# A change to a kernel

A Trainium2 kernel in raw Bass. Each change is traced through the code before it is run; then its result is given, and at the end why.

## The inputs

From the reference program:

~~~python
D_MODEL = 1024
BATCH = 1
SEQ = 256
DEPTH = 1
GRID_W = 64
CTX_LEN = 256
NA_HEADS = 8
NA_HEAD_DIM = 64
NA_WIDTH = NA_HEADS * NA_HEAD_DIM
NA_KH = 8
NA_KW = 16
DN_HEADS = 8
DN_DK = 64
DN_DV = 64
DN_QK_W = DN_HEADS * DN_DK
DN_WIDTH = DN_HEADS * DN_DV
DN_CONV_W = 2 * DN_QK_W + DN_WIDTH
DN_CHUNK = 64
CONV_K = 3
ROPE_BASE = 10000.0
EPS = 1e-6
PROJ_WIDTH = 4 * NA_WIDTH + DN_CONV_W + DN_WIDTH + 4 * DN_HEADS + 2 * D_MODEL
DEPTH_2 = 2
CHUNK = 64
SGU_GROUPS = 4
SGU_GROUP_DIM = 64
SGU_WIDTH = SGU_GROUPS * SGU_GROUP_DIM
SGU_BLOCK = 128
RET_HEADS = 4
RET_KDIM = 64
RET_VDIM = 64
POOL_WINDOWS = (2, 4, 8, 16)
POOL_GROUP_DIM = 64
POOL_WIDTH = 4 * POOL_GROUP_DIM
MLA_HEADS = 4
MLA_Q_RANK = 256
MLA_KV_RANK = 128
MLA_NOPE_DIM = 64
MLA_ROPE_DIM = 32
MLA_V_DIM = 64
Q_BLOCK = 128
N_BRANCH = 4
BRANCH_WIDTH = 256
D_FF = 2816
PLE_DIM = 256
ALPHA = (2 * DEPTH_2) ** 0.25
BETA = (8 * DEPTH_2) ** -0.25
LN_EPS = 1e-5
RMS_EPS = 1e-6
GN_EPS = 1e-5
IN_COLS = sum(IN_SIZES)
def setup_inputs(seed=0):
    out = dict(first_inputs(seed))
    for name, value in second_inputs(seed + 1).items():
        if name != "x":
            out[name + "_2"] = value
    return out
def setup_inputs(seed=0):
    import zlib
    import numpy as np
    out = dict(_drawn_inputs(seed))
    spreads = {}
    factors = {'ctx': 4.095,
     'mod_b': 8.0,
     'norm_w': 8.0,
     'na_q_norm': 8.0,
     'na_k_norm': 8.0,
     'na_rpb': 8.0,
     'dn_A_log': 2.939,
     'dn_norm_w': 8.0,
     'sgu_ln_g_2': 8.0,
     'sgu_ln_b_2': 8.0,
     'sgu_b_2': 3.332,
     'pool_scale_2': 5.162,
     'mla_q_norm_2': 8.0,
     'mla_kv_norm_2': 8.0}
    for name, (base, spread) in spreads.items():
        noise = np.random.default_rng([zlib.crc32(name.encode()), seed]).standard_normal(out[name].shape)
        drawn = base * np.exp(spread * noise) if base else spread * noise
        out[name] = jnp.asarray(drawn.astype(out[name].dtype))
    for name, factor in factors.items():
        out[name] = (out[name] * factor).astype(out[name].dtype)
    return out
~~~

## The kernel

This version passes the check below. Parts that the changes do not touch are left out, as marked.

~~~python
import concourse.bass as bass
from concourse import mybir
from contextlib import ExitStack
import numpy as np
P = 128
T = 256
D = 1024
KD = D // P
LAYERS = 2
FF = 2816
FK = FF // P
FB = FF // 256
H1, HD = 8, 64
RING = 4
SLOT = 4 * 512
# ... lines 16 to 24 left out
for _name, _width in [("level_f", 2 * P), ("level_b", 2 * P), ("block", 8), ("unit", 64), ("na_mask", 64), ("cos", 2 * 32), ("sin", 2 * 32)]:
# ... lines 26 to 60 left out
def build(nc, stream, const, const_2, par1, par2, ln_params, rpb_bands, x_in, ctx_in, positions, out):
# ... lines 62 to 68 left out
    with ctx:
        def sb(name, cols, dt=f32):
            return ctx.enter_context(nc.sbuf_tensor(name, [P, cols], dt))
        sems = {}
        def S(name):
            if name not in sems:
                sems[name] = ctx.enter_context(nc.semaphore(name))
            return sems[name]
# ... lines 77 to 110 left out
        def K(name, a=0, b=None):
            at, width = CONST[name] if name in CONST else CONST_2[name]
            return cst[:, at + a:at + (width if b is None else b)]
# ... lines 114 to 116 left out
        ident = K("ident")
# ... lines 118 to 137 left out
        U = [Z, Z + 8192]
        gm = [carve(u, 8, P) for u in U]
        Bm = [carve(u + 1024, 8, P) for u in U]
        Xi = [carve(u + 2048, 8, P) for u in U]
        Xt = [carve(u + 3072, 8, P) for u in U]
# ... lines 143 to 149 left out
        Lt = [[ring[:, s % RING * SLOT + 1024 * d:s % RING * SLOT + 1024 * d + 1024]
# ... lines 151 to 158 left out
        Xp = spare(1600, 256)
        xtmp = spare(1856, 256)
        Xc = [spare(2112 + 128 * d, 128).rearrange("p (h c) -> p h c", c=16) for d in range(2)]
# ... lines 162 to 195 left out
        on = tiny(2, 8)
# ... lines 197 to 265 left out
        def changing(x, d, lev):
            v = x.rearrange("p h (g x s) -> p h g x s", x=2, s=2 ** lev)
# ... lines 268 to 277 left out
        def moved(eng, name):
            b, use = groups[name]
            eng.wait_ge(empty[b], use + 1)
        def summed(eng, name):
            b, use = groups[name]
            eng.wait_ge(full[b], use + 1)
# ... lines 284 to 292 left out
        block = ctx.enter_context(nc.Block())
        @block.tensor
        def _(pe):
# ... lines 296 to 311 left out
            def owe(ins, sem=None):
                if sem is not None:
                    ins.then_inc(sem, 1)
                elif state["owed"]:
# ... lines 316 to 412 left out
                for t in range(4):
                    tr(o[:, t * P:(t + 1) * P], cact[:, c % 2, t * P:(t + 1) * P], sem if t == 3 else None)
            for blk in range(3):
                w, done = chunks(KD, keep=True)
                for j in range(4):
                    c = blk * 4 + j
                    o, sem = open_bank(("dn", c))
                    for k in range(KD):
                        if c == 0:
                            moved(pe, ("xnT", k))
                        mm(o, w(k)[:, j * P:(j + 1) * P], hT[:, k, :], k == 0, k == KD - 1,
                           sem if k == KD - 1 else None)
                    if c >= 1:
                        dn_transpose(c - 1)
                done()
            w, done = chunks(KD, 32)
            o, sem = open_bank("ba")
            for t in range(4):
                for k in range(KD):
                    mm(o[:, t * 32:(t + 1) * 32], hT[:, k, t * P:(t + 1) * P], w(k), k == 0, k == KD - 1,
                       sem if t == 3 and k == KD - 1 else None)
            done("ba")
            dn_transpose(11)
            split_gemm("naq", hT_hi, hT_lo, [0, 1], KD)
            split_gemm("nak", hT_hi, hT_lo, [0, 1, 2, 3], KD)
            split_gemm("nav", hT_hi, hT_lo, [0, 1, 2, 3], KD)
            split_gemm("naz", hT_hi, hT_lo, [0, 1], KD)
            split_gemm("dnz", hT_hi, hT_lo, [0, 1], KD)
            for b in range(4):
                split_gemm(f"g1_{b}", hT_hi, hT_lo, [0, 1], KD)
            pe.wait_ge(S("qk_ready"), 1)
            for t in range(4):
                o, sem = open_bank(("dkT", t))
                for p in range(4):
                    tr(o[:, p * P:(p + 1) * P], dntok[:, t, 512 + p * P:512 + (p + 1) * P], sem if p == 3 else None)
            for t in range(2):
                o, sem = open_bank(("dqT", t))
                for p in range(4):
                    tr(o[:, p * P:(p + 1) * P], dntok[:, t, p * P:(p + 1) * P], sem if p == 3 else None)
            pe.wait_ge(S("g_ready"), 1)
            o, sem = open_bank("gc")
            gc = o[:, 0:192].rearrange("p (t n) -> p t n", n=48)
            for n, (m, d) in enumerate([("upper_incl", 0), ("lower_incl", 1), ("lower", 0), ("upper", 1),
                                        ("ones", 0), ("ones", 1)]):
                mm(gc[:, :, n * 8:n * 8 + 8], K(m), lg[:, :, d * 8:d * 8 + 8], sem=sem if n == 5 else None)
            def two(name, n, d, body, parity=False):
                for half in range(2):
                    o, sem = open_bank((name, n, d, half))
                    for i in range(4):
                        body(2 * i + half if parity else 4 * half + i, o[:, i * P:(i + 1) * P], sem if i == 3 else None)
            def decays(n):
                for d in range(2):
                    u = 2 * n + d
                    pe.wait_ge(S("gm"), u + 1)
                    incl = K("upper_incl") if d == 0 else K("lower_incl")
                    two("Et", n, d, lambda h, o, sem: mm(o, gm[d][:, h, :], incl, sem=sem))
                    pe.wait_ge(S("kb"), u + 1)
                    o, sem = open_bank(("kbT", n, d))
                    for p in range(4):
                        tr(o[:, p * P:(p + 1) * P], kb[d][:, p * P:(p + 1) * P], sem if p == 3 else None)
            def key_products(n):
                for d in range(2):
                    t = ORDER[d][n]
                    moved(pe, ("kbT", n, d))
                    def kk(h, o, sem):
                        r = slice(64 * (h % 2), 64 * (h % 2) + 64)
                        mm(o, dkT[r, h // 2, t * P:(t + 1) * P], kbT[d][r, h // 2, :], sem=sem)
                    two("KK", n, d, kk, True)
            def level(n, lev):
                for d in range(2):
                    pe.wait_ge(S("Bt"), 4 * n + 2 * (lev - 4) + d + 1)
                    if lev == 4:
                        moved(pe, ("X1", n, d, 0))
                        moved(pe, ("X1", n, d, 1))
                    else:
                        moved(pe, ("Z4", n, d))
                    o, sem = open_bank((f"Y{lev}", n, d))
                    for h in range(8):
                        mm(o[:, h * 64:(h + 1) * 64].rearrange("p (g s) -> p g s", s=2 ** lev), Bm[d][:, h, :],
                           changing(Xi[d], d, lev)[:, h, :, :], sem=sem if h == 7 else None)
                for d in range(2):
                    moved(pe, (f"Y{lev}", n, d))
                    if lev == 5:
                        moved(pe, ("XT4", n, d, 0))
                        moved(pe, ("XT4", n, d, 1))
                    o, sem = open_bank((f"Z{lev}", n, d))
                    for h in range(8):
                        mm(o[:, h * 64:(h + 1) * 64], Xt[d][:, h, :], Yl[d][:, h * 64:(h + 1) * 64],
                           sem=sem if h == 7 else None)
                for d in range(2):
                    moved(pe, (f"Z{lev}", n, d))
                    two(f"XT{lev}", n, d, lambda h, o, sem: tr(o, Xi[d][:, h, :], sem))
            def last_level(n):
                for d in range(2):
                    a, c = early[d], late[d]
                    moved(pe, ("Z5", n, d))
                    o, sem = open_bank(("Y6", n, d))
                    for h in range(8):
                        mm(o[c, h * 64:(h + 1) * 64], Lt[n % 2][d][a, h, c], Xi[d][a, h, a], sem=sem if h == 7 else None)
                for d in range(2):
                    a, c = early[d], late[d]
                    moved(pe, ("Y6", n, d))
                    moved(pe, ("XT5", n, d, 0))
                    moved(pe, ("XT5", n, d, 1))
                    o, sem = open_bank(("Z6", n, d))
                    for h in range(8):
                        mm(o[a, h * 64:(h + 1) * 64], Yl[d][c, h * 64:(h + 1) * 64], Xt[d][c, h, c],
                           sem=sem if h == 7 else None)
            def state_products(n):
                for d in range(2):
                    t = ORDER[d][n]
                    if n:
                        moved(pe, ("SU", n - 1, d))
                        o, sem = open_bank(("KS", n, d))
                        for p in range(4):
                            mm(o[:, p * P:(p + 1) * P], dkT[:, p, t * P:(t + 1) * P], sblk[:, d, p, :],
                               sem=sem if p == 3 else None)
                if n == 2:
                    moved(pe, ("dqT", 0))
                    moved(pe, ("dqT", 1))
                for d in range(2):
                    t = ORDER[d][n]
                    if t < 2:
                        o, sem = open_bank(("QS", n, d))
                        for p in range(4):
                            mm(o[:, p * P:(p + 1) * P], dqT[:, p, t * P:(t + 1) * P], sblk[:, d, p, :],
                               sem=sem if p == 3 else None)
                for d in range(2):
                    t = ORDER[d][n]
                    if t < 2:
                        def kq(h, o, sem):
                            r = slice(64 * (h % 2), 64 * (h % 2) + 64)
                            mm(o, dkT[r, h // 2, t * P:(t + 1) * P], dqT[r, h // 2, t * P:(t + 1) * P], sem=sem)
                        two("KQ", n, d, kq, True)
            for t in range(4):
                moved(pe, ("dkT", t))
            decays(0)
            key_products(0)
            for n in range(4):
                for d in range(2):
                    pe.wait_ge(S("X16"), 2 * n + d + 1)
                    two("X1", n, d, lambda h, o, sem: tr(o, (Xi if d else Xt)[d][:, h, :], sem))
# ... lines 555 to 572 left out
                for d in range(2):
                    pe.wait_ge(S("R"), 2 * n + d + 1)
                    moved(pe, ("Z6", n, d))
                    o, sem = open_bank(("VN", n, d))
                    for h in range(8):
                        mm(o[:, h * 64:(h + 1) * 64], Xt[d][:, h, :], Rr[d][:, h * 64:(h + 1) * 64],
                           sem=sem if h == 7 else None)
                for d in range(2):
                    t = ORDER[d][n]
                    moved(pe, ("VN", n, d))
# ... lines 583 to 632 left out
            def merged_features(half):
                to_features("m1T", lambda t, k: m1[:, t, k * P:(k + 1) * P], "m1", None, (2 * half, 2 * half + 1))
# ... lines 635 to 640 left out
            for i in range(16):
                if i == 2:
                    pe.wait_ge(S("gdiag"), 2)
                    for half in range(2):
                        o, sem = open_bank(("gbc", half))
                        mm(o, K("ones"), m1[:, half, 0:512], sem=sem)
# ... lines 647 to 661 left out
            for half in range(2):
                for q in range(2):
                    moved(pe, ("m1T", 2 * half + q))
                for cb in range(2):
                    w, done = chunks(4)
                    for k in range(4):
                        for t, (o, sem) in enumerate(outs[cb]):
                            mm(o, m1T[:, 4 * half + k, t * P:(t + 1) * P], w(k), half == 0 and k == 0,
                               half == 1 and k == 3, sem if half == 1 and k == 3 else None)
                    done((f"wo1_{cb}", 1) if half else None)
                    if half == 0 and cb == 0:
# ... lines 673 to 694 left out
            for L in range(LAYERS):
# ... lines 696 to 722 left out
                for q in range(2):
                    o, sem = open_bank((f"pl{L}", q))
                    for i in range(2):
                        g = 2 * q + i
                        pm = K("pool_mean", g * 384, (g + 1) * 384)
# ... lines 728 to 826 left out
                x_features(2)
                for cb in range(2):
                    split_gemm((f"pg{L}", cb), xT_hi, xT_lo, [0, 1], KD, pairs=None if cb else f"xT{L}2")
                pe.wait_ge(S(f"pT_lo{L}"), 1)
                source = split_chunks()
                for cb in range(2):
                    split_gemm((f"pp{L}", cb), pT_hi, pT_lo, [0, 1], 2, 512, source, 2 * cb)
                source[1](((f"pp{L}", 1), 1))
                ffn(L, 2)
            assert state["slot"] == SLOTS_1 + LAYERS * SLOTS_L, state
            for t, s in enumerate(BIAS_SLOTS):
                slot_free[s] = S("nmx"), 8 * t + 8
        @block.sync
        def _(sp):
            sp.dma_start(pr1[:, :], par1).then_inc(S("par_first_in"), 16)
            for s in range(SLOTS_1 + LAYERS * SLOTS_L):
                if s >= RING:
                    freed(sp, s - RING)
                if s in LT_SLOTS:
                    for d in range(2):
                        summed(sp, ("Y6", 3, d))
                if s in BIAS_SLOTS:
                    t = BIAS_SLOTS.index(s)
                    for r in range(2):
                        row = 2 * t + r
                        sp.dma_start(bias[t][64 * r:64 * r + 64, :, :], rpb_bands[:, :, (3 - row) * 64:(7 - row) * 64])\
                          .then_inc(S("bias_in"), 16)
                    continue
                sp.dma_start(ring[:, (s % RING) * SLOT:(s % RING + 1) * SLOT],
                             stream[s - len([x for x in BIAS_SLOTS if x < s]), :, :])\
                  .then_inc(S(f"slot{s % RING}_loaded"), 16)
        @block.gpsimd
        def _(pool):
            pool.dma_start(xtok, x_in.rearrange("(t p) f -> p t f", p=P)).then_inc(S("x_in"), 16)
            pool.dma_start(ctxtok, ctx_in.rearrange("(t p) f -> p t f", p=P)).then_inc(S("ctx_in"), 16)
            pool.dma_start(cst[:, 0:CONST_FIRST], const).then_inc(S("const_in"), 16)
            pool.dma_start(pos_i[:, :], positions).then_inc(S("pos_in"), 16)
            parted = [0]
            def part(upto):
                while parted[0] < min(upto, SPLIT_1):
                    j = parted[0]
                    s = SPLIT_SLOTS[j] % RING
                    for i in range(2):
                        pool.wait_ge(S("w_hi_done"), 2 * j + i + 1)
                        at = i * SLOT // 2, (i + 1) * SLOT // 2
                        hi, lo = parts(j)
                        nc.gpsimd.tensor_tensor(lo[:, at[0]:at[1]], ring[:, s * SLOT + at[0]:s * SLOT + at[1]],
                                                hi[:, at[0]:at[1]].bitcast(f32), ALU.subtract)\
                            .then_inc(S("w_lo_first"), 1)
                    parted[0] += 1
            part(SPLIT_1)
            pool.wait_ge(S("const_in"), 16)
            mul = lambda o, a, b: nc.gpsimd.tensor_tensor(o, a, b, ALU.mult)
            pool.wait_ge(S("g_ready"), 1)
            pool.wait_ge(S("qk_ready"), 1)
            pool.wait_ge(S("beta"), 1)
            summed(pool, ("g1_3", 1))
            def keys(t):
                return dntok[:, t, 512:1024].rearrange("p (h e) -> p h e", e=64)
            def scaled(n):
                for d in range(2):
                    t = ORDER[d][n]
                    if n:
                        for half in range(2):
                            summed(pool, ("Et", n - 1, d, half))
                        summed(pool, ("kbT", n - 1, d))
                    mask = K("lower") if d == 0 else K("upper")
                    mul(gm[d][:, :, :], lg[:, t, d * 8:d * 8 + 8].unsqueeze(2).to_broadcast([P, 8, P]),
# ... lines 895 to 901 stand in the diff
                    scaled(n + 1)
                for d in range(2):
                    t = ORDER[d][n]
                    if t < 2:
                        for half in range(2):
                            moved(pool, ("KK", n, d, half))
                        incl = K("upper_incl") if d == 0 else K("lower_incl")
                        mul(Et[n % 2][d], Et[n % 2][d], incl.unsqueeze(1).to_broadcast([P, 8, P])).then_inc(S("Etm"), 1)
                for d in range(2):
                    t = ORDER[d][n]
                    if n < 3:
                        if n:
                            summed(pool, ("SU", n - 1, d))
                        mul(kdec[d].rearrange("p (h e) -> p h e", e=64), keys(t),
                            egc[:, t, 16 + d * 8:24 + d * 8].unsqueeze(2).to_broadcast([P, 8, 64]))\
                            .then_inc(S("kdec"), 1)
                if n == 0:
                    pool.wait_ge(S("bias_in"), 16 * 4)
                    for t in range(2):
# ... lines 921 to 926 stand in the diff
            for L in range(LAYERS):
                if L:
                    pool.wait_ge(S(f"x{L}0_tok"), 2)
                else:
                    pool.wait_ge(S("x00"), 4)
                    pool.dma_start(cst[:, CONST_COMMON:CONST_COLS], const_2).then_inc(S("const2_in"), 16)
                pool.dma_start(pr2, par2[L, :, :]).then_inc(S(f"par{L}_in"), 16)
                ln_load(L, 1)
                for which in (1, 2):
                    pool.wait_ge(S(f"x{L}{which}_tok"), 2)
                    ln_load(L, which + 1)
        @block.scalar
        def _(act):
            chain = [0]
            def note(ins):
                chain[0] += 1
                ins.then_inc(S("act_chain"), 1)
            def link(ins):
                note(ins)
                act.wait_ge(S("act_chain"), chain[0])
            A = nc.scalar.activation
            def copy(o, i):
                return A(o, i, ACT.Copy)
            def by128(ps):
                return ps.rearrange("p (a b) -> p a b", b=P)
            def evacuate(name, o, view=None):
                ps, free = take(act, name)
                copy(o, ps if view is None else view(ps)).then_inc(free, 1)
            act.wait_ge(S("par_first_in"), 16)
            A(silu_c[:, :, :], P1("c").rearrange("p (k c) -> p k c", c=2), ACT.Silu).then_inc(S("silu_c"), 1)
            act.wait_ge(S("x_in"), 16)
            act.wait_ge(S("ctx_in"), 16)
            for t in range(4):
                src = xtok[:, t, :] if t < 2 else ctxtok[:, t - 2, :]
                link(A(sq[:, t, :], src, ACT.Square, accum_out=ss1[:, t:t + 1]))
            act.wait_ge(S("eps"), 3)
            A(rs1[:, 0:4], ss1[:, 0:4], ACT.Sqrt, bias=eps6, scale=1.0 / D).then_inc(S("rs1"), 1)
            act.wait_ge(S("modv"), 1)
            for k in range(KD):
                ps, free = take(act, ("xnT", k))
                for i in range(2):
                    ins = A(hT[:, k, i * T:(i + 1) * T], ps[:, i * T:(i + 1) * T], ACT.Identity,
                            bias=modv[:, k, i:i + 1], scale=hscale[:, k, i:i + 1])
                    if i == 1:
                        ins.then_inc(free, 1)
            act.wait_ge(S("pads"), 2)
            def to_tokens(c):
                evacuate(("dnt", c), dntok[:, :, c * P:(c + 1) * P], by128)
            headed = [0]
            def head(upto):
                while headed[0] < upto:
                    j = headed[0]
                    slot = SPLIT_SLOTS[j]
                    loaded(act, slot)
                    if j >= HALVES:
                        freed(act, SPLIT_SLOTS[j - HALVES])
                    for i in range(2):
                        at = (slot % RING) * SLOT + i * SLOT // 2
                        copy(parts(j)[0][:, i * SLOT // 2:(i + 1) * SLOT // 2], ring[:, at:at + SLOT // 2])\
                            .then_inc(S("w_hi_done"), 1)
                    headed[0] += 1
            for c in range(13):
                if c < 12:
                    if c >= 2:
                        act.wait_ge(S("conv"), c - 1)
                    evacuate(("dn", c), raw[:, c % 2, :, 1:257], lambda ps: ps.rearrange("p (s t) -> p s t", s=2))
                if c >= 1:
                    act.wait_ge(S("conv"), c)
                    if c >= 3:
                        summed(act, ("dnt", c - 3))
# ... lines 997 to 1041 left out
            def decays(n):
                for d in range(2):
                    if n > 1 and ORDER[d][n - 2] < 2:
                        summed(act, ("PO", n - 2, d))
                    for half in range(2):
                        ps, free = take(act, ("Et", n, d, half))
                        A(Et[n % 2][d][:, 4 * half:4 * half + 4, :], by128(ps), ACT.Exp).then_inc(free, 1)
                    evacuate(("kbT", n, d), kbT[d], by128)
            def level(n, lev):
                for d in range(2):
                    evacuate((f"Y{lev}", n, d), Yl[d])
                for d in range(2):
                    for half in range(2):
                        evacuate((f"XT{lev}", n, d, half), Xt[d][:, 4 * half:4 * half + 4, :], by128)
            decays(0)
            for n in range(4):
                for d in range(2):
                    for half in range(2):
                        evacuate(("X1", n, d, half), (Xt if d else Xi)[d][:, 4 * half:4 * half + 4, :], by128)
# ... lines 1061 to 1072 left out
                for d in range(2):
                    ps, free = take(act, ("Z6", n, d))
                    A(Xt[d][early[d], :, late[d]], ps[early[d], :].rearrange("p (h e) -> p h e", e=64), ACT.Copy,
                      scale=-1.0).then_inc(free, 1)
                for d in range(2):
                    evacuate(("VN", n, d), Vn[d])
# ... lines 1079 to 1081 left out
            for i in range(18):
                if i == 16:
                    o1_features((2, 3))
                if i >= 2:
                    if i >= 5:
                        summed(act, ("nao", i - 5))
# ... lines 1088 to 1092 left out
                if i == 4:
                    for half in range(2):
                        evacuate(("gbc", half), gate_bc[:, half * 512:(half + 1) * 512])
# ... lines 1096 to 1133 left out
            for L in range(LAYERS):
# ... lines 1135 to 1224 left out
                def probs(h):
                    if h >= 2:
                        summed(act, (f"mo{L}", h - 2))
# ... lines 1228 to 1255 left out
        @block.vector
        def _(dve):
            chain = [0]
            def note(ins):
                chain[0] += 1
                ins.then_inc(S("dve_chain"), 1)
            def link(ins):
                note(ins)
                dve.wait_ge(S("dve_chain"), chain[0])
            V_ = nc.vector
            def mul(o, a, b):
                return V_.tensor_tensor(o, a, b, ALU.mult)
# ... lines 1268 to 1273 left out
            def wide(v, e):
                return v.unsqueeze(2).to_broadcast([v.shape[0], v.shape[1], e])
            def over(v, n):
                return v.unsqueeze(1).to_broadcast([v.shape[0], n, v.shape[1]])
# ... lines 1278 to 1280 left out
            note(V_.memset(sblk, 0.0))
# ... lines 1282 to 1286 left out
            for t in range(2):
                link(V_.tensor_scalar(ang[:, t, :], K("inv_freq"), posf[:, t:t + 1], None, ALU.mult))
# ... lines 1289 to 1315 left out
            summed(dve, "ba")
# ... lines 1317 to 1321 left out
            add(zz, pv[:, :, 16:32], over(P1("dt_bias"), 4)).then_inc(free, 1)
# ... lines 1323 to 1326 left out
            for t in range(4):
                link(mul(sq[:, t, :], dntok[:, t, 0:1024], dntok[:, t, 0:1024]))
                note(V_.tensor_reduce(hn[:, t, :], heads(sq[:, t, :]), AX, ALU.add))
            dve.wait_ge(S("dve_chain"), chain[0])
            V_.tensor_scalar(hn, hn, 0.0, None, ALU.add).then_inc(S("hn"), 1)
            moved(dve, ("nak", 3))
            for j in range(6):
                src = naq[:, j, :] if j < 2 else nak[:, j - 2, :]
                link(mul(sq[:, j % 4, 0:512], src, src))
                note(V_.tensor_reduce(nan_[:, j, :], heads(sq[:, j % 4, 0:512]), AX, ALU.add))
            dve.wait_ge(S("dve_chain"), chain[0])
# ... lines 1338 to 1345 left out
            for t in range(2):
# ... lines 1347 to 1349 left out
                cos = K("cos", t * 32, t * 32 + 32).rearrange("p (g e) -> p g e", e=16).unsqueeze(1).to_broadcast([P, 16, 2, 16])
                sin = K("sin", t * 32, t * 32 + 32).rearrange("p (g e) -> p g e", e=16).unsqueeze(1).to_broadcast([P, 16, 2, 16])
                a, b = v[:, :, :, 0, :], v[:, :, :, 1, :]
                note(mul(tmp[0], a, cos))
                note(mul(tmp[1], b, sin))
                note(mul(tmp[2], b, cos))
                link(mul(tmp[3], a, sin))
                note(sub(a, tmp[0], tmp[1]))
                ins = add(b, tmp[2], tmp[3])
                if t:
                    ins.then_inc(S("qk_ready"), 1)
            dve.wait_ge(S("ez"), 2)
            V_.tensor_scalar(az, ez, 1.0, None, ALU.add).then_inc(S("e1"), 1)
            dve.wait_ge(S("e1"), 1)
            dve.wait_ge(S("ln1p"), 1)
            link(V_.tensor_scalar(az, az, -1.0, None, ALU.add))
            link(mul(t16, t16, ez))
            link(V_.tensor_scalar(lg, az, 0.0, None, ALU.is_equal))
            link(add(az, az, lg))
            link(mul(lg, lg, ez))
            link(V_.reciprocal(az, az))
            link(mul(t16, t16, az))
            link(add(t16, t16, lg))
            link(V_.scalar_tensor_tensor(t16, zz, 0.0, t16, ALU.max, ALU.add))
            link(V_.tensor_scalar(alog, alog, -1.0, None, ALU.mult))
            mul(lg, t16, over(alog, 4)).then_inc(S("g_ready"), 1)
            for j in range(6):
                dst = naq[:, j, :] if j < 2 else nak[:, j - 2, :]
                link(mul(heads(dst), heads(dst), wide(nan2[:, j, :], 64)))
                ins = mul(heads(dst), heads(dst), over(P1("q_norm" if j < 2 else "k_norm"), 8))
                ins.then_inc(S("na_norm"), 1)
            dve.wait_ge(S("na_norm"), 6)
            V_.tensor_scalar(nmx[:, 0:2], rs1[:, 0:2], 0.0, None, ALU.mult).then_inc(S("na_ready"), 1)
            def halves(name, n, d, body, parity=False):
                for half in range(2):
                    ps, free = take(dve, (name, n, d, half))
                    body(slice(half, 8, 2) if parity else slice(4 * half, 4 * half + 4), ps.rearrange("p (a b) -> p a b", b=P)).then_inc(free, 1)
            def lower(n):
                for d in range(2):
                    for half in range(2):
                        moved(dve, ("Et", n, d, half))
                    halves("KK", n, d, lambda h, ps: mul(Lt[n % 2][d][:, h, :], ps, Et[n % 2][d][:, h, :]), True)
            def invert(n):
                for d in range(2):
                    for half in range(2):
                        moved(dve, ("KK", n, d, half))
                    for q in range(4):
                        r = slice(32 * q, 32 * q + 32)
                        note(V_.transpose(Lp[d][r, 0:256].rearrange("p (a x) -> p a x", x=32),
                                          Lt[n % 2][d][r, :, r].rearrange("p h (a c) -> p a h c", c=4)))
                x4 = Xp.rearrange("p (g j c) -> p g j c", j=16, c=4)
                note(V_.tensor_copy(x4, K("unit").rearrange("p (j c) -> p j c", c=4).unsqueeze(1)
                                    .to_broadcast([P, 4, 16, 4])))
                dve.wait_ge(S("dve_chain"), chain[0])
                u5 = Uf.rearrange("p (d b j i) -> p d b j i", d=2, b=2, i=16)
                for d in range(2):
                    diagonal = Lp[d].rearrange("p (b x) -> p b x", x=144)[:, :, 0:128]\
                        .rearrange("p b (a r) -> p b a r", r=32)[:, :, :, 0:16]
                    for c in range(4):
                        if d:
                            o = u5[:, d, :, :, :].rearrange("p b (a c) i -> p b a c i", c=4)[:, :, :, c, :]
                        else:
                            o = u5[:, d, :, :, :].rearrange("p b j (a c) -> p b a j c", c=4)[:, :, :, :, c]
                        note(V_.stream_shuffle(o, diagonal, [x // 4 * 4 + c for x in range(32)]))
                dve.wait_ge(S("dve_chain"), chain[0])
                u4 = Uf.rearrange("p (g j i) -> p g j i", j=16, i=16)
                for i in range(15, 0, -1):
                    c = i // 4
                    tmp = xtmp[:, 0:16 * i].rearrange("p (g j c) -> p g j c", g=4, c=4)[:, :, :, c:4]
                    link(mul(tmp, u4[:, :, 0:i, i].unsqueeze(3).to_broadcast([P, 4, i, 4 - c]),
# ... lines 1420 to 1441 stand in the diff
                    ps, free = take(dve, (f"Z{lev}", n, d))
                    x = changing(Xi[d], d, lev)
# ... lines 1444 to 1450 stand in the diff
                if n < 3:
                    lower(n + 1)
                for d in range(2):
                    t = ORDER[d][n]
                    v = heads(dntok[:, t, 1024:1536])
                    R = heads(Rr[d])
                    bt = wide(beta[:, t, d * 8:d * 8 + 8], 64)
                    cum = wide(egc[:, t, d * 8:d * 8 + 8], 64)
                    if n:
                        ps, free = take(dve, ("KS", n, d))
                        mul(R, heads(ps), cum).then_inc(free, 1)
                        moved(dve, ("KS", n, d))
                        link(sub(R, v, R))
                        mul(R, R, bt).then_inc(S("R"), 1)
                    else:
                        mul(R, v, bt).then_inc(S("R"), 1)
                for d in range(2):
                    t = ORDER[d][n]
                    cum = wide(egc[:, t, d * 8:d * 8 + 8], 64)
                    if t < 2:
                        ps, free = take(dve, ("QS", n, d))
                        if n == 2:
                            mul(heads(odn[:, t, :]), heads(ps), cum).then_inc(free, 1)
                        else:
                            mul(heads(dtmp), heads(ps), cum).then_inc(free, 1)
                            moved(dve, ("QS", n, d))
                            link(add(odn[:, t, :], odn[:, t, :], dtmp))
                for d in range(2):
                    if ORDER[d][n] < 2:
                        dve.wait_ge(S("Etm"), 2 * (n - 2) + d + 1)
                        halves("KQ", n, d, lambda h, ps: mul(Et[n % 2][d][:, h, :], Et[n % 2][d][:, h, :], ps), True)
# ... lines 1482 to 1488 stand in the diff
                        whole = egc[:, t, 32 + 8 * d:40 + 8 * d].rearrange("p (a x) -> p a x", x=2)
                        ps, free = take(dve, ("SU", n, d))
                        pv = ps.rearrange("p (a b) -> p a b", b=P)
                        for x in range(2):
                            r = slice(64 * x, 64 * x + 64)
                            s = sblk[r, d, :, 64 * x:64 * x + 64]
                            if n:
                                link(mul(s, s, wide(whole[r, :, x], 64)))
                                ins = add(s, s, pv[r, :, 64 * x:64 * x + 64])
                            else:
                                ins = V_.tensor_copy(s, pv[r, :, 64 * x:64 * x + 64])
                            if x:
                                ins.then_inc(free, 1)
                    if t < 2:
                        if n == 2:
                            moved(dve, ("QS", n, d))
                        ps, free = take(dve, ("PO", n, d))
                        add(odn[:, t, :], odn[:, t, :], ps).then_inc(free, 1)
                        moved(dve, ("PO", n, d))
            sq2 = mtmp
            first = lambda cb: slice(cb * 512, (cb + 1) * 512)
            def gated(br, cb, t):
                ps, free = take(dve, (f"u{br}{cb}", t))
                gt = gates1[:, t, br * 1024 + cb * 512:br * 1024 + (cb + 1) * 512]
                o = m1[:, t, first(cb)]
                if br == 1:
                    mul(o, ps, gt).then_inc(free, 1)
                else:
                    mul(mtmp[:, 0:512], ps, gt).then_inc(free, 1)
                    moved(dve, (f"u0{cb}", t))
                    moved(dve, (f"u1{cb}", t))
                    add(o, o, mtmp[:, 0:512]).then_inc(S("m1"), 1)
                    dve.wait_ge(S("m1"), 2 * cb + t + 1)
            def attended(t):
                mul(ona[:, t, :], ona[:, t, :], naz[:, t, :]).then_inc(S("ona_out"), 1)
            dve.wait_ge(S("bias"), 2)
            for i in range(20):
                if i < 16:
                    t, h = divmod(i, 8)
                    b, use = groups[("nas", i)]
                    summed(dve, ("nas", i))
                    ps = bank(b)
                    link(add(ps[:, 0:T], ps[:, 0:T], bias[t][:, h, :]))
                    V_.tensor_reduce(nmx[:, i:i + 1], ps, AX, ALU.max, negate=True).then_inc(S("nmx"), 1)
                if i >= 4:
                    t, h = divmod(i - 4, 8)
                    moved(dve, ("nas", i - 4))
                    link(V_.reciprocal(rinv[:, i - 4:i - 3], rsum[:, i - 4:i - 3]))
                    ps, free = take(dve, ("nao", i - 4))
                    V_.tensor_scalar(ona[:, t, h * 64:(h + 1) * 64], ps[:, 0:64], rinv[:, i - 4:i - 3], None, ALU.mult)\
                        .then_inc(free, 1)
                if i == 1:
                    for half in range(2):
                        gcol = modv[:, 16 + 4 * half:20 + 4 * half, 0]
                        mul(m1[:, half, 0:512].rearrange("p (a b) -> p a b", b=P), over(ident, 4), wide(gcol, P))\
                            .then_inc(S("gdiag"), 1)
                if i == 4:
                    for t in range(2):
                        link(mul(sq2[:, 0:512], odn[:, t, :], odn[:, t, :]))
                        link(V_.tensor_reduce(hn[:, t, 0:8], heads(sq2[:, 0:512]), AX, ALU.add))
                    V_.tensor_scalar(hn[:, 2, 0:8], hn[:, 1, 0:8], 0.0, None, ALU.mult).then_inc(S("on"), 1)
                if i == 9:
                    dve.wait_ge(S("on2"), 1)
                    link(V_.reciprocal(on, on))
                    for t in range(2):
                        link(mul(heads(odn[:, t, :]), heads(odn[:, t, :]), wide(on[:, t, :], 64)))
                        link(mul(heads(odn[:, t, :]), heads(odn[:, t, :]), over(P1("dn_norm"), 8)))
                        mul(odn[:, t, :], odn[:, t, :], dnz[:, t, :]).then_inc(S("odn_out"), 1)
# ... lines 1557 to 1591 left out
            def x_features(L, which):
                for q in range(4):
# ... lines 1594 to 1596 left out
                    if L or which:
                        value = xT_sum[:, 2 * q:2 * q + 2, :]
                        for i in range(2):
                            gain, shift = ln_column(L, which, 2 * q + i)
                            note(V_.tensor_scalar(value[:, i, :], ps[:, i * T:(i + 1) * T], gain, shift,
                                                  ALU.mult, ALU.add))
                        dve.wait_ge(S("dve_chain"), chain[0])
                    hi = xT_hi[:, 2 * q:2 * q + 2, :]
                    sub(xT_lo[:, 2 * q:2 * q + 2, :], value, hi.bitcast(f32)).then_inc(free, 1)
            def stats(L, which, t, half):
                link(V_.bn_stats(st6[:, t, 6 * half:6 * half + 6], xtok[:, t, half * 512:(half + 1) * 512]))
                if half:
# ... lines 1609 to 1626 left out
            def ffn(L, f, j, after):
# ... lines 1628 to 1632 left out
                for cb in range(FB):
                    part(j + 2 * cb + 4)
                    for t in range(2):
                        if cb >= 2:
                            summed(dve, (f"hT{L}{f}", cb - 2))
# ... lines 1638 to 1655 left out
            for L in range(LAYERS):
# ... lines 1657 to 1674 left out
                note(mul(wsgu, par("sgu_w").rearrange("p (g t) -> p g t", t=P), over(K("upper_incl"), 4)))
# ... lines 1676 to 1681 left out
                for t in range(2):
# ... lines 1683 to 1686 left out
                    cos, sin = (over(cs2[:, t, i, 0:32], 8) for i in range(2))
                    tmp = [rot[:, i // 2, (i % 2) * 256:(i % 2 + 1) * 256].rearrange("p (h e) -> p h e", e=32)
                           for i in range(4)]
                    note(mul(tmp[0], a, cos))
                    note(mul(tmp[1], b, sin))
                    note(mul(tmp[2], b, cos))
                    link(mul(tmp[3], a, sin))
                    note(sub(a, tmp[0], tmp[1]))
# ... lines 1695 to 1712 left out
                for t in range(2):
# ... lines 1714 to 1716 left out
                    note(mul(rt4[:, 0, 0:16], a, cos))
                    note(mul(rt4[:, 1, 0:16], b, sin))
                    note(mul(rt4[:, 2, 0:16], b, cos))
                    link(mul(rt4[:, 3, 0:16], a, sin))
                    note(sub(kpe[:, t, 0:16], rt4[:, 0, 0:16], rt4[:, 1, 0:16]))
                    link(add(kpe[:, t, 16:32], rt4[:, 2, 0:16], rt4[:, 3, 0:16]))
                part(at + 15)
                for t in range(2):
# ... lines 1725 to 1728 left out
                    note(mul(yb[:, t, 0:256], yb[:, t, 0:256], prj[:, t, 0:256]))
                part(at + 17)
                dve.wait_ge(S("const2_in"), 16)
                for h in range(4):
                    ps, free = take(dve, (f"rs{L}", h))
                    mul(RP[:, h, :], ps[:, 0:384], K("ret_mask", h * 384, (h + 1) * 384)).then_inc(free, 1)
                for t in range(2):
# ... lines 1736 to 1739 left out
                    cos, sin = (over(cs2[:, t, i, 32:48], 4) for i in range(2))
                    tmp = [rt4[:, i, :].rearrange("p (h e) -> p h e", e=16) for i in range(4)]
                    note(mul(tmp[0], a, cos))
                    note(mul(tmp[1], b, sin))
                    note(mul(tmp[2], b, cos))
                    link(mul(tmp[3], a, sin))
                    note(sub(a, tmp[0], tmp[1]))
                    link(add(b, tmp[2], tmp[3]))
                    k = mla_k[:, t, :].rearrange("p (h e) -> p h e", e=96)
                    V_.tensor_copy(k[:, :, 64:96], over(kpe[:, t, :], 4)).then_inc(S(f"mqk{L}"), 1)
# ... lines 1750 to 1772 left out
                for h in range(5):
                    if h < 4:
                        if h == 2:
                            part(at + 27)
                        if h >= 2:
                            summed(dve, (f"mpT{L}", h - 2))
                        ps, free = take(dve, (f"ms{L}", h))
                        s = msc[:, h % 2, :]
                        add(s, ps[:, 0:384], K("mla_mask")).then_inc(free, 1)
                        moved(dve, (f"ms{L}", h))
                        note(V_.tensor_reduce(mmx[:, h % 2, 0:1], s[:, 0:P], AX, ALU.max, negate=True))
# ... lines 1784 to 1844 left out
        @block.sync
# ... lines 1846 to 1870 left out
def constants():
# ... lines 1872 to 1876 left out
    c["level_f"] = np.concatenate(levels, axis=1)
    c["level_b"] = np.concatenate([m.T for m in levels], axis=1)
    c["block"] = i[:, None] // 16 == np.arange(8)
# ... lines 1880 to 1975 left out
~~~

## The check

Each version is built for the chip and then run in the instruction-level simulator with its race detector on. The run must end, and the outputs must be finite and agree with the reference within bounds. A version can fail by a data race, a semaphore race, a deadlock, NaN or inf, wrong values, a read of memory that it has not written, or a refusal by the build. The simulator fills memory that was never written with NaN and refuses most reads of bytes that still belong to an earlier tile.

## Change 1, to the kernel above

~~~diff
--- before.py
+++ after.py
@@ -895,7 +895,23 @@
                         mask.unsqueeze(1).to_broadcast([P, 8, P])).then_inc(S("gm"), 1)
                     mul(kb[d].rearrange("p (h e) -> p h e", e=64), keys(t),
                         beta[:, t, d * 8:d * 8 + 8].unsqueeze(2).to_broadcast([P, 8, 64])).then_inc(S("kb"), 1)
+            def expand(n):
+                for d in range(2):
+                    pool.wait_ge(S("Xc"), 2 * n + d + 1)
+                    if n:
+                        summed(pool, ("VN", n - 1, d))
+                    mul((Xi if d else Xt)[d].rearrange("p h (b c) -> p h b c", c=16),
+                        Xc[d].unsqueeze(2).to_broadcast([P, 8, 8, 16]),
+                        K("block").unsqueeze(1).unsqueeze(3).to_broadcast([P, 8, 8, 16])).then_inc(S("X16"), 1)
+                for d in range(2):
+                    for half in range(2):
+                        moved(pool, ("KK", n, d, half))
+                    if n:
+                        summed(pool, ("Y5", n - 1, d))
+                    lm = "level_f" if d == 0 else "level_b"
+                    mul(Bm[d], Lt[n % 2][d], K(lm, 0, P).unsqueeze(1).to_broadcast([P, 8, P])).then_inc(S("Bt"), 1)
             scaled(0)
+            expand(0)
             moved(pool, "gc")
             for n in range(4):
                 if n < 3:
@@ -921,6 +937,8 @@
                         b64 = bias[t].rearrange("p h (y c) -> p (h y) c", c=64)
                         nc.gpsimd.tensor_tensor(b64, b64, K("na_mask").unsqueeze(1).to_broadcast([P, 32, 64]), ALU.add)\
                             .then_inc(S("bias"), 1)
+                if n < 3:
+                    expand(n + 1)
             def ln_load(L, which):
                 pool.dma_start(lnp, ln_params[L, (which - 1) * 2 * D:which * 2 * D].rearrange("(a b) -> a b", b=D)
                                .partition_broadcast(P)).then_inc(S("ln_in"), 16)
@@ -1420,22 +1438,14 @@
                              x4[:, :, i, c:4].unsqueeze(2).to_broadcast([P, 4, i, 4 - c])))
                     link(sub(x4[:, :, 0:i, c:4], x4[:, :, 0:i, c:4], tmp))
                 for d in range(2):
-                    note(V_.transpose(Xc[d].rearrange("p h (a c) -> p a h c", c=4),
-                                      Xp[:, 128 * d:128 * d + 128].rearrange("p (x a) -> p a x", a=4)))
-                dve.wait_ge(S("dve_chain"), chain[0])
-                for d in range(2):
                     if n:
-                        summed(dve, ("VN", n - 1, d))
-                    mul((Xi if d else Xt)[d].rearrange("p h (b c) -> p h b c", c=16),
-                        Xc[d].unsqueeze(2).to_broadcast([P, 8, 8, 16]),
-                        K("block").unsqueeze(1).unsqueeze(3).to_broadcast([P, 8, 8, 16])).then_inc(S("X16"), 1)
+                        dve.wait_ge(S("X16"), 2 * (n - 1) + d + 1)
+                    V_.transpose(Xc[d].rearrange("p h (a c) -> p a h c", c=4),
+                                 Xp[:, 128 * d:128 * d + 128].rearrange("p (x a) -> p a x", a=4)).then_inc(S("Xc"), 1)
             def coupling(n, lev):
                 for d in range(2):
                     lm = "level_f" if d == 0 else "level_b"
-                    if lev == 5:
-                        summed(dve, ("Y4", n, d))
-                    elif n:
-                        summed(dve, ("Y5", n - 1, d))
+                    summed(dve, ("Y4", n, d))
                     mul(Bm[d], Lt[n % 2][d], over(K(lm, (lev - 4) * P, (lev - 3) * P), 8)).then_inc(S("Bt"), 1)
             def update(n, lev):
                 for d in range(2):
@@ -1444,7 +1454,6 @@
                     sub(x, x, ps.rearrange("p (h g s) -> p h g s", h=8, s=2 ** lev)).then_inc(free, 1)
             lower(0)
             invert(0)
-            coupling(0, 4)
             for n in range(4):
                 coupling(n, 5)
                 update(n, 4)
@@ -1482,7 +1491,6 @@
                 update(n, 5)
                 if n < 3:
                     invert(n + 1)
-                    coupling(n + 1, 4)
                 for d in range(2):
                     t = ORDER[d][n]
                     if n < 3:
~~~

### Trace

1. The hunks, in order.
 - Pool gains `expand(n)`: it waits `Xc`, writes `Xi`/`Xt` and increments `X16`, then waits KK moved and Y5, writes `Bm[d]` from `Lt[n % 2][d]` and increments `Bt`. `expand(0)` stands after `scaled(0)` and before `moved(pool, "gc")`.
 - Pool calls `expand(n + 1)` at the end of loop trips 0 to 2, after the `bias_in` block.
 - DVE `invert` loses the expansion. Its transpose into `Xc[d]` now waits `X16` and increments a new semaphore `Xc`. `coupling` always waits Y4.
 - `coupling(0, 4)` is dropped.
 - `coupling(n + 1, 4)` is dropped.

2. Operands of the Pool work. `Xi`, `Xt` and `Bm` are carved from `Z`; `Xc` is a `spare` area; `Lt` is in `ring`; the masks are in `cst`. All are indexed as SBUF, so the rule of the Trainium skill's PSUM page that GpSimd cannot touch PSUM is not met. `Xc[d].unsqueeze(2)` gives [P,8,1,16] broadcast to [P,8,8,16]. `K("block")` has 8 columns and becomes [P,8,8,16]. `K(lm, 0, P)` is the same slice that `(lev - 4) * P` gave at level 4. The shapes close, and `pool.wait_ge(S("const_in"), 16)` stands earlier for the masks.

3. `Xc` counts. DVE increments once per d per n: 1,2 at n=0; 3,4 at n=1; 7,8 at n=3. Pool waits `2 * n + d + 1`, the same numbers, and only DVE increments. For reuse at n=1, DVE waits `X16` >= 1 (d=0) and >= 2 (d=1), which are Pool's reads of `Xc` at n=0; at n=3 it waits 5 and 6. Pool is now the only incrementer of `X16`, and PE waits 1 to 8 in the same order. Pool starting n=0 needs no free wait. This closes.

4. Is the transpose's source safe without the removed `dve_chain` wait? The last write of `Xp` is `link(sub(x4...))`, which waits before the transpose. The next overwrite of `Xp` is in the next `invert`, after DVE has passed Z4 and Z5. Those depend on X1, hence `X16`, hence Pool's wait on `Xc`, so the old transposes are complete. This closes.

5. Are the writes of `Xi`/`Xt` ordered after their old readers? At n=1 Pool waits `summed(pool, ("VN", 0, d))`, the same wait DVE used. VN reads `Xt[d]` after PE has waited Z6 moved, and Z6 came after XT5 moved, so the transposes of `Xi` are past. DVE's `update(n, 4)` writes `Xi` only after Z4, whose Y4 waited on X1 moved. This closes.

6. Is the `Lt` read on Pool ordered? Pool waits both `("KK", n, d, half)` moved; DVE's KK products write `Lt` and increment that free semaphore. For rounds 0 and 1 the next write to that half of `Lt` is `lower(n + 2)` in trip n+1. Before it, DVE waits the Y4 of round n for both d in `coupling(n, 5)`. If Y4 for d=1 truly follows Pool's level-4 product this closes; that premise is tested in step 8.

7. Can Pool's new order deadlock? `expand(0)` needs DVE `invert(0)`, which needs Et and KK of round 0; those need `gm` and `kb` from `scaled(0)`, issued before. `scaled(1)` comes after it, and PE's round-0 key products precede the loop. In trip 0, `bias_in` now stands in front of `expand(1)`. The sync queue also waits `("Y6", 3, d)` for `LT_SLOTS`; would `bias_in` sit behind that? The list values are left out. But trip 0 of the old code already had `bias_in` before `scaled(2)`, and Y6 of round 3 needs `scaled(2)` and `scaled(3)`, so a bias load behind that wait could never have completed in the passing version. Trip 0's `kdec` is issued before `expand(1)`, and VN of round 0 needs only R and Z6. `expand(3)` follows trip 2's `kdec` and waits VN and Y5 of round 2. No cycle in the printed lines. PE lines 555 to 572 are left out.

8. `Bt` counts. Before, all increments came from DVE in queue order: 1,2 level 4; 3,4 level 5; 5,6 level 4 of round 1. PE waits `4 * n + 2 * (lev - 4) + d + 1`. Now Pool gives the level-4 pair and DVE the level-5 pair. In round 0:
 - Pool finishes `Bm[0]`: `Bt` = 1, and starts the product for `Bm[1]`.
 - PE at level 4, d=0 waits `Bt` >= 1, multiplies with `Bm[0]`, and closes bank `("Y4", 0, 0)`.
 - DVE in `coupling(0, 5)`, d=0 waits only `summed(dve, ("Y4", n, d))`, rewrites `Bm[0]`, and increments `Bt`.
 - PE at level 4, d=1 waits `Bt` >= 2.
 Does anything hold DVE's increment behind Pool's second one? In the printed lines Y4 for d=0 needs `Bt` >= 1 and X1 of d=0. X1 of d=1 would show only Pool's `X16` >= 2, which precedes both `Bm` products. DVE's wait for Y4 of d=1 comes after its d=0 increment. No printed wait makes DVE observe Pool's level-4 d=1 product.

9. The consequence. In round 3 `Bt` can reach 14 by Pool d=0 plus DVE d=0, and PE then reads `Bm[1]` while Pool is still writing it. Queue order does not help, because two engines increment one counter. The window is plausible too: by the Trainium skill's GPSIMD page a two-input elementwise op costs about 2.6 cycles per element, so Pool's 1024 elements take over 2 us, against about 1.2 us for the DVE product plus PE's eight short matmuls. Even where Pool is first, the two increments are unordered with respect to the wait for 14.

10. Middle and last rounds. At n=1, Pool's 5 and 6 follow DVE's 3 and 4, since `Xc` >= 3 comes later in the DVE queue. At n=3, values 13 and 14 are Pool's, and DVE's d=0 increment can supply 14. PE's level-5 waits come later, so the level-4 d=1 wait is the exposed one in that round.

11. `Bm` overwrites. Pool waits Y5 of n-1 before level 4 and DVE waits Y4 before level 5, so `Bm[0]` is safe. Only `Bm[1]` loses its order, through the shared count.

12. Weighing. No deadlock, shape or operand fault appears. The missing order on `Bt` holds on every schedule as an ambiguity: PE's wait for 14 can be met by increments from Pool or DVE. The unordered read of `Bm[1]` is its consequence and ranks second. The forecast is a semaphore race on `Bt`.

Verdict before the run: it fails with a semaphore race (chance of passing: 6 in 100).

### Result

The version failed with a semaphore race.

~~~text
SemaphoreRace: DVE (I-13292) increments semaphore 132:Bt from 14 to 15 and is not ordered after PE (I-2218)'s wait for it >= 14, which can be met by Pool (I-10251) (incremented it to 14) and also by this update: on hardware the wait may pass after either.
~~~

## Trying a fix

Step 8 found this. In round 3, Pool's level-4 product for d=1 brings `Bt` to 14; DVE's level-5 product for d=0, counted from 14 to 15, waits only for Y4 of d=0. PE's wait for 14 needs a counter that Pool alone raises.

~~~diff
--- before.py
+++ after.py
@@ -481,5 +481,5 @@
             def level(n, lev):
                 for d in range(2):
-                    pe.wait_ge(S("Bt"), 4 * n + 2 * (lev - 4) + d + 1)
+                    pe.wait_ge(S("Bt4" if lev == 4 else "Bt"), 2 * n + d + 1)
                     if lev == 4:
                         moved(pe, ("X1", n, d, 0))
@@ -910,5 +910,5 @@
                         summed(pool, ("Y5", n - 1, d))
                     lm = "level_f" if d == 0 else "level_b"
-                    mul(Bm[d], Lt[n % 2][d], K(lm, 0, P).unsqueeze(1).to_broadcast([P, 8, P])).then_inc(S("Bt"), 1)
+                    mul(Bm[d], Lt[n % 2][d], K(lm, 0, P).unsqueeze(1).to_broadcast([P, 8, P])).then_inc(S("Bt4"), 1)
             scaled(0)
             expand(0)
~~~

Pool alone raises `Bt4` and DVE alone raises `Bt`, each by two per round, so `2 * n + d + 1` names one product. Y4 then follows Pool's product of its own d, which also orders the `Bm` rewrite and the later `Lt` write. Remaining risks are one more semaphore, a left-out wait on the old `Bt` count, and a left-out tile sharing bytes with `Xc`, which Pool now reads later. None is visible, so a pass is likely. Chance of passing: 85 in 100.

The patched version passed the check.

The pass confirms the shared count as the fault and, in the simulator, the two-counter cure; the patched version was not run on a chip. It cures the race, adds no wait and gives up only one more semaphore. "PE's wait for 14 needs a counter that Pool alone raises" is too strong: DVE waiting for Y4 of both `d` before its first increment would also close it. No printed line shows another place to mend.

## Why change 1 failed

By the semaphore rule, an increment that a `>=` wait did not count is safe when ordered after the wait or after the increments it counted; here neither held. Before the change, DVE's queue order protected the count.

A chip's outcome is open. By the Trainium skill's SBUF page, the shared port lock would delay DVE's two-input product if Pool's SBUF-reading product started first, but it replaces no semaphore order.

The trace in hindsight. The forecast was right, with the right cause. Step 8 found the shared count, and step 10 carried it to the last round.

Recounted, 1024 elements at 2.6 cycles and 1.2 GHz is about 2.2 us, and (1024+151)/0.96 is about 1.2 us, so both figures stand. Step 9's conclusion that the window is plausible does not follow from them: it compares the durations as if the two products ran side by side, and leaves out the shared port lock. The forecast does not depend on that window.

Step 7 rested partly on left-out PE lines and the slot lists. The patched version, which keeps the same Pool order, settles its deadlock doubt. It also settles, for the simulator, the `Xc` handshake and the removed `dve_chain` wait.

To carry over. When part of a counted series of products moves to another engine, check for each wait value whether the other engine's next increment could supply it before the intended one; an order seen for d=0 proves nothing for d=1.
